# A change to a kernel

A Trainium2 kernel in raw Bass. Each change is traced through the code before it is run; then its result is given, and at the end why.

## The inputs

From the reference program:

~~~python
D_MODEL = 1024
BATCH = 1
SEQ = 512
DEPTH = 2
DEC_BATCH = 8
DEC_SEQ = 4
PAST_LEN = 2048
PAGE_SIZE = 128
HEAD_DIM = 64
NSA_W = D_MODEL // 2
GM_W = D_MODEL // 4
POOL_W = D_MODEL // 4
MIX_W = NSA_W + GM_W + POOL_W
N_HEADS = NSA_W // HEAD_DIM
N_KV_HEADS = 2
GROUP = N_HEADS // N_KV_HEADS
CMP_STRIDE = 16
CMP_LEN = 2 * CMP_STRIDE
CMP_HID = HEAD_DIM
SLC_BLOCK = 64
SLC_TOPK = 16
WINDOW = 512
WIN_QB = 128
SLC_QC = 32
FORCE_SCORE = 1.0e4
ROPE_THETA = 10000.0
SCALE = HEAD_DIM ** -0.5
GM_HEADS = GM_W // HEAD_DIM
GM_CHUNK = 128
POOL_GROUPS = 4
POOL_GW = POOL_W // POOL_GROUPS
POOL_WINDOWS = (2, 4, 8, 16)
POOL_HIST = max(POOL_WINDOWS) - 1
D_FF = 256 * ((8 * D_MODEL // 3 + 255) // 256)
ALPHA = (2 * DEPTH) ** 0.25
BETA = (8 * DEPTH) ** -0.25
LN_EPS = 1e-5
Q_W = N_HEADS * HEAD_DIM
KV_W = 2 * N_KV_HEADS * HEAD_DIM
GATE_W = 3 * N_HEADS
N_IN = SPLITS[-1] + POOL_W
kernel_name = 'nsa_gmlp_pool_hybrid_step'
~~~

The reference program's inputs, by name, type and shape:

~~~text
x_prompt: float32 [1, 512, 1024]
x_sample: float32 [8, 4, 1024]
cache_kv_cmp: float32 [2, 160, 128, 2, 2, 64]
cache_kv_slc: float32 [2, 160, 128, 2, 2, 64]
state_kv_win: float32 [2, 8, 512, 2, 2, 64]
state_pool: float32 [2, 8, 15, 256]
page_table: int32 [8, 16]
ln_g: float32 [2, 3, 1024]
ln_b: float32 [2, 3, 1024]
ffn_w_in: float32 [2, 2, 1024, 5632]
ffn_w_out: float32 [2, 2, 2816, 1024]
w_in: float32 [2, 1024, 2072]
w_o: float32 [2, 1024, 1024]
cmp_pe: float32 [2, 2, 32, 64]
cmp_w1: float32 [2, 2, 32, 64, 64]
cmp_w2: float32 [2, 2, 64, 64]
gm_ln_g: float32 [2, 256]
gm_ln_b: float32 [2, 256]
gm_ws: float32 [2, 4, 128, 128]
gm_b: float32 [2, 4, 128]
pool_w: float32 [2, 4, 64, 64]
pool_scale: float32 [2, 256]
~~~

## The kernel

This version passes the check below. Parts that the changes do not touch are left out, as marked.

~~~python
import numpy as np
import concourse.bass as bass
from concourse import mybir
from contextlib import ExitStack
F32 = mybir.dt.float32
FR = mybir.dt.float32r
BF16 = mybir.dt.bfloat16
I32 = mybir.dt.int32
ACT = mybir.ActivationFunctionType
ALU = mybir.AluOpType
X = mybir.AxisListType.X
ds = bass.ds
P = 128
DEPTH, D, DFF = 2, 1024, 2816
TP, B, TS = 512, 8, 4
NS = B * TS
T = TP + NS
TH = T // 2
KD, KF = D // P, DFF // P
PAST, PAGE, NPG = 2048, 128, 16
# ... lines 21 to 23 left out
CW, NCH = 352, 6
PJW = CW * NCH
# ... lines 26 to 33 left out
NPHYS = B * NPG * 5 // 4
LOT = 8
NW = 4
NC_S, NC_P = PAST // 16 - 1, TP // 16 - 1
NTOP = 13
WINS = (2, 4, 8, 16)
NWI, NWO, NCR = 50, 22, 18
# ... lines 41 to 56 left out
def at(l, per_layer, n):
    return l * per_layer + n
def build(nc, x_in, wi, wo, cmp_t, slc_k, slc_v, win_k, win_v, win_rows, hist_rows, table, par, consts, tri,
          o_x, o_cmp_p, o_cmp_s, o_slc_p, o_slc_s, o_win_p, o_win_s, o_pool_p, o_pool_s, o_gv):
    ctx = ExitStack()
    sb = lambda n, s, d=F32: ctx.enter_context(nc.sbuf_tensor(n, s, d))
    sem = lambda n: ctx.enter_context(nc.semaphore(n))
    with ctx:
# ... lines 65 to 93 stand in the diff
        TRI = sb("TRI", [P, 2, P], BF16)
        peb = sb("peb", [HD, 2])
        sm = sb("sm", [P, 192])
        pt_sb = sb("pt_sb", [1, B * NPG], I32)
        PS = ctx.enter_context(nc.psum_tensor("PS", [P, 8, 512], F32))
        cat = R[:, :].rearrange("p (k t) -> p k t", k=KD)
# ... lines 100 to 105 left out
        sil = Z[:, 0:2 * T].rearrange("p (a h t) -> p a h t", a=2, h=2)
        sq = Z[:, 0:T]
        mu, rs = Z[:, 2 * T:3 * T], Z[:, 3 * T:4 * T]
        ysum, qsum = Z[:, 4 * T:5 * T], Z[:, 5 * T:6 * T]
        WOF = WO[:, :, :].rearrange("p a n -> p (a n)")
# ... lines 111 to 129 left out
        pooled = Z[:, 0:2 * T].rearrange("p (a t) -> p a t", a=2)
# ... lines 131 to 145 left out
        x_loaded, par_loaded, tab_loaded = sem("x_loaded"), sem("par_loaded"), sem("tab_loaded")
        con_loaded = sem("con_loaded")
        wi_full = [sem("wi_full0"), sem("wi_full1")]
        wo_full = [sem("wo_full0"), sem("wo_full1")]
        cr_full = [sem("cr_full0"), sem("cr_full1")]
        wi_done, wo_done, cr_freed = sem("wi_done"), sem("wo_done"), sem("cr_freed")
        sil_ready, gu_freed = sem("sil_ready"), sem("gu_freed")
        y_ready, y_added, sq_ready = sem("y_ready"), sem("y_added"), sem("sq_ready")
        sums_ready, stats_ready, var_ready, std_ready = (sem("sums_ready"), sem("stats_ready"), sem("var_ready"),
                                                         sem("std_ready"))
        xn_ready, x_ready = sem("xn_ready"), sem("x_ready")
        pj_ready, pj_freed, acts_done = sem("pj_ready"), sem("pj_freed"), sem("acts_done")
        rope_ready, gvar_ready, gstd_ready, gv_ready = (sem("rope_ready"), sem("gvar_ready"), sem("gstd_ready"),
                                                        sem("gv_ready"))
        tr_ready, tr_freed = sem("tr_ready"), sem("tr_freed")
        pe_ready, peb_ready = sem("pe_ready"), sem("peb_ready")
        cm_ready, cm_freed, hp_ready, hid_ready = sem("cm_ready"), sem("cm_freed"), sem("hp_ready"), sem("hid_ready")
        w2_ready, kc_ready = sem("w2_ready"), sem("kc_ready")
        sm_pe, sm_dve, sm_act, sm_toact = sem("sm_pe"), sem("sm_dve"), sem("sm_act"), sem("sm_toact")
        sk_ready, sk_freed = sem("sk_ready"), sem("sk_freed")
        cp_pe, cp_dve, cp_act, cp_toact = sem("cp_pe"), sem("cp_dve"), sem("cp_act"), sem("cp_toact")
        sc_ready, nm_ready, p_ready, pt_ready = sem("sc_ready"), sem("nm_ready"), sem("p_ready"), sem("pt_ready")
        weighted = sem("weighted")
        ptc_ready, pv_done, o_freed = sem("ptc_ready"), sem("pv_done"), sem("o_freed")
        gm_ready, gm_done = sem("gm_ready"), sem("gm_done")
        pd_ready, pd_done, pl_ready, pl_done = sem("pd_ready"), sem("pd_done"), sem("pl_ready"), sem("pl_done")
        ct_ready, ct_done = sem("ct_ready"), sem("ct_done")
        stored, out_stored = sem("stored"), sem("out_stored")
# ... lines 174 to 179 stand in the diff
            eng.sem_inc(waited, 1)
        NST = 14
        block = ctx.enter_context(nc.Block())
        @block.sync
        def _(sp):
            def load_wi(l, s, p):
                sp.wait_ge(wi_done, at(l, NWI, s + 1))
                sp.dma_start(WI[:, p, :, :], wi[ds(l * NWI + s, 1), :, :].rearrange("o p (k n) -> p (o k) n", k=16)
                             ).then_inc(wi_full[p], 16)
            def load_wo(l, s, p):
                sp.wait_ge(wo_done, at(l, NWO, s + 1))
                sp.dma_start(WO[:, p, :], wo[ds(l * NWO + s, 1), :, :].rearrange("o p n -> p (o n)")
                             ).then_inc(wo_full[p], 16)
            def ffn_in(l, bi):
                with sp.Fori(0, KF // 2) as i:
                    for p in range(2):
                        load_wi(l, bi + 2 * i + p, p)
            def ffn_out(l, bo):
                with sp.Fori(0, KD // 2) as i:
                    for p in range(2):
                        load_wo(l, bo + 2 * i + p, p)
            def load_pages(l, first, n, src, p, width):
                with sp.Fori(0, n // LOT) as g:
                    pages = nc.values_load_multi_w_load_instructions(
                        pt_sb[0:1, ds(first + LOT * g, LOT)], engines=[mybir.EngineType.SP],
                        min_val=0, max_val=NPHYS - 1)[1]
                    for j, page in enumerate(pages):
                        sp.dma_start(CR[:, p, ds((LOT * g + j) * width, width)],
                                     src[ds(l * NPHYS + page, 1), :, :].rearrange("o p n -> p (o n)")
# ... lines 209 to 214 left out
            own(sp)
            with sp.Fori(0, DEPTH) as l:
# ... lines 217 to 220 left out
                own(sp)
                with sp.Fori(0, B // 2) as i:
                    for p in range(2):
# ... lines 224 to 226 left out
                        own(sp)
                        load_pages(l, b * NPG, NPG, cmp_t, p, 256)
                with sp.Fori(0, NCH // 2) as i:
                    for p in range(2):
                        load_wo(l, KD + 2 * i + p, p)
                sp.wait_ge(wo_done, at(l, NWO, KD + NCH + 2))
                own(sp)
                def load_pairs(first, src):
                    with sp.Fori(0, B // 4) as i:
                        for p in range(2):
                            sp.wait_ge(cr_freed, at(l, NCR, first + 1 + 2 * i + p))
                            own(sp)
                            load_pages(l, (2 * i + p) * 2 * NPG, 2 * NPG, src, p, 128)
                load_pairs(B, slc_k)
                for p, src in ((0, win_k), (1, win_v)):
                    sp.wait_ge(cr_freed, at(l, NCR, B + 4 + p + 1))
                    sp.dma_start(CR[:, p, :], src[ds(l, 1), :, :].rearrange("o p n -> p (o n)")
                                 ).then_inc(cr_full[p], 16)
                load_pairs(B + 6, slc_v)
                with sp.Fori(0, 2) as i:
# ... lines 247 to 249 left out
                ffn_out(l, KD + NCH)
            sp.wait_ge(x_ready, 24 * DEPTH + 8 + 1)
            sp.dma_start(o_x, x[:, :, :]).then_inc(out_stored, 16)
            sp.wait_ge(out_stored, 16)
        @block.gpsimd
# ... lines 255 to 261 stand in the diff
            pool.drain().then_inc(set_up, 1)
            def low_wi(n, p):
                pool.wait_ge(wi_rounded, n)
                nc.gpsimd.tensor_tensor(wi_lo[:, p, :, :], WI[:, p, :, :], wi_hi[:, p, :, :].bitcast(F32),
# ... lines 266 to 272 stand in the diff
                    pool.wait_ge(x_ready, n + k)
                    nc.gpsimd.tensor_tensor(xs[:, 1, k, :], x[:, k, :], xs[:, 0, k, :].bitcast(F32),
                                            ALU.subtract).then_inc(x_split, 1)
            pool.sem_inc(wi_split, 1)
            low_x(2)
            with pool.Fori(0, DEPTH) as l:
                pool.wait_ge(x_ready, at(l, 24, 8 + 1))
                own(pool)
                pool.dma_start(PR[:, :], par[ds(l, 1), :, :].rearrange("o p n -> p (o n)")).then_inc(par_loaded, 16)
                low_wi(at(l, 2 * KF, 2), 1)
# ... lines 283 to 294 stand in the diff
                pool.dma_start(lw(o_pool_p, "o s n -> (o s) n"), pj[P - 15:P, NT - 1, C_P:C_P + 256]).then_inc(stored, 16)
                ops = lw(o_pool_s, "o b s n -> (o b) s n")
                pool.dma_start(ops[:, 0:11, :], lw(hist_rows, "o b s n -> (o b) s n")[:, 4:15, :]).then_inc(stored, 16)
                pool.dma_start(lw(o_pool_s, "o b s n -> (o b) s n")[:, 11:15, :],
# ... lines 299 to 302 left out
                own(pool)
                for i, (op, os) in enumerate(((o_cmp_p, o_cmp_s), (o_slc_p, o_slc_s), (o_win_p, None))):
                    c0 = C_KV + 256 * i
                    pool.dma_start(op[ds(l, 1)].rearrange("o (t p) n -> p (o t) n", p=P),
# ... lines 307 to 312 left out
                own(pool)
                pool.dma_start(lw(o_gv, "o s n -> (o s) n"), pj[0:NS, NT, C_V:C_V + 256]).then_inc(stored, 16)
                low_wi(at(l, 2 * KF, KF + 1), 0)
                low_x(at(l, 24, 16 + 2))
                low_wi(at(l, 2 * KF, KF + 2), 1)
# ... lines 318 to 323 stand in the diff
        def _(pe):
            def mm(out, lhsT, rhs, start, stop):
                return nc.tensor.matmul(out, lhsT, rhs, start=start, stop=stop, skip_group_check=True)
            def three(out, ws, xk, first, last):
                for n, (i, j) in enumerate(((0, 0), (0, 1), (1, 0))):
                    r = mm(out, ws[i], xk[j], first and n == 0, last and n == 2)
                return r
            def ffn_in(l, f, bi, x_at):
                if f == 0:
                    pe.wait_ge(first_split, at(l, 1, 1))
                    own(pe)
                with pe.Fori(0, KF // 2) as i:
                    for p in range(2):
                        pe.wait_ge(wi_split, at(l, 2 * KF - 1, KF * f + p + 1) + 2 * i)
                        pe.wait_ge(gu_freed, at(l, 44, 22 * f + p + 1) + 2 * i)
                        for side in range(2):
                            for k in range(KD):
                                if p == 0 and side == 0:
                                    pe.wait_ge(x_split, at(l, 24, x_at + k + 1))
                                for a in range(2):
                                    last = three(PS[:, 4 * p + 2 * side + a, 0:TH],
                                                 [w[:, p, 8 * side + k, :] for w in (wi_hi, wi_lo)],
# ... lines 346 to 351 stand in the diff
                with pe.Fori(0, KD // 2) as i:
                    for p in range(2):
                        pe.wait_ge(wo_full[p], 16 * (at(l, NWO // 2, bo // 2 + 1) + i))
                        pe.wait_ge(y_added, at(l, 24, y0 + p + 1) + 2 * i)
                        if beside:
                            beside(i, p, 0)
                        for k in range(KF):
                            for a in range(2):
                                last = mm(PS[:, 2 * p + a, 0:TH], WO[:, p, k * P:(k + 1) * P],
                                          h[:, k, a * TH:(a + 1) * TH], k == 0, k == KF - 1)
                        last.then_inc(wo_done, 1)
                        if beside:
                            beside(i, p, 1)
            def ln_stats(l, s):
                pe.wait_ge(sums_ready, at(l, 3, s + 1))
                for i, src in enumerate((ysum, qsum)):
                    for a in range(2):
                        last = mm(PS[:, 4 + 2 * i + a, 0:TH], ones, src[:, a * TH:(a + 1) * TH], True, True)
                last.then_inc(stats_ready, 1)
# ... lines 371 to 377 stand in the diff
                                if p == 0 and t == 0:
# ... lines 379 to 385 stand in the diff
            def rows_to_cols(l):
                pe.wait_ge(pj_freed, at(l, 30, 30 + 5))
                pe.wait_ge(rope_ready, at(l, 5, 5))
                own(pe)
                for u in range(10):
                    pe.wait_ge(tr_freed, at(l, 10, u + 1))
                    if u >= 8:
                        own(pe)
# ... lines 394 to 424 left out
            def compressed(base, v, n):
# ... lines 426 to 428 left out
                own(pe)
# ... lines 430 to 435 left out
            def compress_pe(l):
                pe.wait_ge(wi_full[0], 16 * at(l, NWI // 2, KF // 2 + 1))
                pe.wait_ge(par_loaded, 16 * at(l, 1, 1))
                pe.wait_ge(gu_freed, at(l, 44, 22 + 2))
# ... lines 440 to 447 left out
            def compress_beside(l):
                def beside(i, p, after):
# ... lines 450 to 452 left out
                    for v in (2 * p, 2 * p + 1):
                        if after:
                            compressed(base, v, NC_S)
# ... lines 456 to 469 left out
            def cmp_scores(l):
                pe.wait_ge(sk_freed, at(l, 8, 4 + 2))
                own(pe)
                for b in range(B):
                    last = mm(PS[0:NC_S, 6, b * 32:(b + 1) * 32], kcT[:, b, :], Qblk[:, b, :, :, :], b == 0, True)
                last.then_inc(sm_pe, 1)
            def cmp_turn(l):
                pe.wait_ge(sm_dve, at(l, 18, 1))
                for a in range(2):
                    last = nc.tensor.transpose(PS[:, 7, a * NC_S:(a + 1) * NC_S], S[0:NC_S, a * P:(a + 1) * P],
                                               ident[0:NC_S, 0:NC_S])
                last.then_inc(sm_pe, 1)
            def cmp_turn_back(l):
                pe.wait_ge(sm_dve, at(l, 18, 2))
                for a in range(2):
                    last = nc.tensor.transpose(PS[0:NC_S, 6, a * P:(a + 1) * P],
                                               S[:, 256 + a * NC_S:256 + (a + 1) * NC_S], ident)
# ... lines 487 to 659 left out
            def pooling(l):
# ... lines 661 to 664 left out
                def means(g):
                    c0, bank = C_P + g * HD, 5 - g % 2 * 3
                    if g == 1:
                        pe.wait_ge(gm_done, at(l, 5, 5))
                        own(pe)
# ... lines 670 to 683 left out
                for g in range(4):
# ... lines 685 to 689 left out
                    own(pe)
                    for a in range(2):
                        last = mm(PS[0:HD, (7, 4)[a], 0:TH], pw[:, g, :],
                                  pooled[0:HD, g % 2, a * TH:(a + 1) * TH], True, True)
# ... lines 694 to 707 left out
            def mixer_out(l):
                pe.wait_ge(ct_done, at(l, 3, 3))
                pe.wait_ge(pl_done, at(l, 4, 4))
                own(pe)
                with pe.Fori(0, 2) as i:
                    for p in range(2):
                        pe.wait_ge(wi_full[p], 16 * (at(l, NWI // 2, (KF + 2) // 2 + 1) + i))
                        for q in range(2):
                            pe.wait_ge(y_added, at(l, 24, 8 + 2 * p + q + 1) + 4 * i)
                            for k in range(KD):
                                for a in range(2):
                                    last = mm(PS[:, 2 * q + a, 0:TH], WI[:, p, 8 * q + k, :],
                                              cat[:, k, a * TH:(a + 1) * TH], k == 0, k == KD - 1)
# ... lines 721 to 724 left out
            pe.sem_inc(wo_done, 2)
# ... lines 726 to 729 left out
            own(pe)
            with pe.Fori(0, DEPTH) as l:
                ffn_in(l, 0, 0, 0)
                compress_pe(l)
                ffn_out(l, 0, 0, 0, compress_beside(l))
# ... lines 735 to 753 left out
                give_back(l)
                gating(l)
                pooling(l)
                turn_rows(l)
# ... lines 758 to 764 stand in the diff
            def af(out, in_, func, **kw):
                return nc.scalar.activation(out, in_, func, **kw)
# ... lines 767 to 775 stand in the diff
                    act.wait_ge(gu_freed, at(l, 44, 22 * f + p + 1) + 2 * i)
                    af(sil[:, p, :, :], PS[:, 4 * p:4 * p + 2, 0:TH], ACT.Silu).then_inc(sil_ready, 1)
                with act.Fori(0, KF // 2 - 1) as i:
# ... lines 779 to 786 stand in the diff
                        if beside:
                            beside(i, p)
                        act.wait_ge(y_added, at(l, 24, 8 * s + p + 3) + 2 * i)
                        af(sq, x[:, ds(2 * i + p, 1), :].rearrange("p o t -> p (o t)"), ACT.Square)\
                            .then_inc(sq_ready, 1)
            def ln(l, s):
                act.wait_ge(var_ready, at(l, 3, s + 1))
                af(rs, rs, ACT.Sqrt, bias=cst("eps")).then_inc(std_ready, 1)
                act.wait_ge(par_loaded, 16 * at(l, 1, 1))
                for k in range(KD):
                    act.wait_ge(xn_ready, at(l, 24, 8 * s + k + 1))
                    af(xs[:, 0, k, :], x[:, k, :], ACT.Identity, bias=lnp[:, s, 1, k:k + 1],
                       scale=lnp[:, s, 0, k:k + 1])
                    act.drain()
                    af(x[:, k, :], x[:, k, :], ACT.Identity, bias=lnp[:, s, 1, k:k + 1],
                       scale=lnp[:, s, 0, k:k + 1]).then_inc(x_ready, 1)
            def project(l):
                def take(i, p):
                    for t in range(5):
                        r = ROWS[t]
                        act.wait_ge(pj_ready, at(l, 30, 5 * p + t + 1) + 10 * i)
                        af(pj[0:r, t, ds(2 * CW * i + CW * p, CW)], PS[0:r, t, 0:CW], ACT.Copy)\
                            .then_inc(pj_freed, 1)
# ... lines 810 to 816 stand in the diff
                for r, ts in ((P, slice(0, NT)), (NS, slice(NT, 5))):
                    af(pj[0:r, ts, C_GT:C_GT + 24], pj[0:r, ts, C_GT:C_GT + 24], ACT.Sigmoid)
                for r, ts in ((P, slice(0, NT)), (NS, slice(NT, 5))):
                    last = af(pj[0:r, ts, C_U:C_U + 512], pj[0:r, ts, C_U:C_U + 512], ACT.Gelu_apprx_tanh)
                last.then_inc(acts_done, 1)
            def gelu(base, v, n):
                act.wait_ge(hp_ready, base + v + 1)
                act.wait_ge(w2_ready, base + v + 1)
                af(hidb[:, 2 + v % 2, :, 0:n], hidb[:, 0, :, 0:n], ACT.Gelu_apprx_tanh,
                   bias=peb[:, v % 2:v % 2 + 1]).then_inc(hid_ready, 1)
            def compress_pe(l):
                act.wait_ge(pe_ready, at(l, 1, 1))
                af(peb[:, :], PS[0:HD, 7, 0:2], ACT.Copy)
                act.drain().then_inc(peb_ready, 1)
            def compress_beside(l):
                def beside(i, p):
                    for v in (2 * p, 2 * p + 1):
                        gelu(at(l, 18, 0) + 4 * i, v, NC_S)
                return beside
            def cmp_exp(l):
                act.wait_ge(sm_toact, at(l, 4, 2))
                for a in range(2):
                    last = af(S[:, 256 + a * NC_S:256 + (a + 1) * NC_S], PS[:, 7, a * NC_S:(a + 1) * NC_S], ACT.Exp,
                              bias=s2[:, 2 + a:3 + a], scale=SCALE, accum_out=s2[:, 4 + a:5 + a])
                last.then_inc(sm_act, 1)
            def cols_exp(l, scores, k):
                act.wait_ge(sm_toact, at(l, 4, k))
                af(scores, scores, ACT.Exp, scale=SCALE)
                af(snew, snew, ACT.Exp, scale=SCALE).then_inc(sm_act, 1)
            def key_scores(l, j):
                for q in range(2):
                    b = 2 * j + q
                    act.wait_ge(sk_ready, at(l, 8, b + 1))
                    af(R[:, 0:4096].rearrange("p (c n) -> p c n", c=NPG)[:, :, b * 32:b * 32 + 32],
                       PS[:, 6 + q, :].rearrange("p (c n) -> p c n", c=NPG), ACT.Copy).then_inc(sk_freed, 1)
            def prompt_compressed(l):
                act.wait_ge(sm_toact, at(l, 4, 1))
                af(cp_rows, cp_rows, ACT.Exp, scale=SCALE).then_inc(sm_act, 1)
                key_scores(l, 0)
            def prompt_attention(l):
                def turned(u):
# ... lines 858 to 862 left out
                    af(ptbuf[:, w % 2, 0:t + 1, u % 2 * P:(u % 2 + 1) * P],
                       PS[:, 2 + u % 2, 0:n].rearrange("p (c n) -> p c n", n=P), ACT.Copy).then_inc(ptc_ready, 1)
                for u in range(64 + 3):
                    if u >= 3:
                        turned(u - 3)
                    if u < 64:
# ... lines 869 to 872 left out
                        af(pbuf[:, u % 3, 0:n], PS[:, u % 2, 0:n], ACT.Exp, bias=nmx[:, u:u + 1], scale=SCALE,
# ... lines 874 to 883 left out
            def pooling(l):
                for g in range(4):
                    act.wait_ge(pl_ready, at(l, 4, g + 1))
                    for a in range(2):
                        last = af(cat[g % 2 * HD:g % 2 * HD + HD, 6 + g // 2, a * TH:(a + 1) * TH],
                                  PS[0:HD, (7, 4)[a], 0:TH], ACT.Copy, scale=prm("ps", HD)[:, g:g + 1])
# ... lines 890 to 894 left out
            for k in range(KD):
                af(xs[:, 0, k, :], x[:, k, :], ACT.Copy).then_inc(x_ready, 1)
            with act.Fori(0, DEPTH) as l:
                round_wi(l, 0, 0, 0)
                round_wi(l, 0, 1, 0)
# ... lines 900 to 908 stand in the diff
                af(grs, gmv[:, :, 1], ACT.Sqrt, bias=cst("eps")).then_inc(gstd_ready, 1)
                for v in range(2):
                    gelu(at(l, 18, 16), v, NC_P)
                prompt_compressed(l)
                prompt_attention(l)
                pooling(l)
                squares(l, 1)
                round_wi(l, KF + 6, 0, 0)
# ... lines 917 to 923 stand in the diff
            V = nc.vector
            def settle():
                dve.drain()
            def tt(out, a, b, op):
                return V.tensor_tensor(out, a, b, op)
            def ffn_in(l, f):
                if f == 0:
                    dve.wait_ge(wi_rounded, at(l, 2 * KF, 1))
                    tt(wi_lo[:, 0, :, :], WI[:, 0, :, :], wi_hi[:, 0, :, :].bitcast(F32), ALU.subtract)\
                        .then_inc(first_split, 1)
                with dve.Fori(0, KF // 2) as i:
                    for p in range(2):
                        dve.wait_ge(sil_ready, at(l, 44, 22 * f + p + 1) + 2 * i)
# ... lines 937 to 942 stand in the diff
                settle()
                with dve.Fori(0, KD // 2) as i:
                    for p in range(2):
                        if beside:
                            beside(i, p, 0)
                        if s == 1:
                            dve.wait_ge(y_ready, at(l, KD, p + 1) + 2 * i)
                        else:
                            dve.wait_ge(wo_done, at(l, NWO, (KD + NCH) * (s // 2) + p + 3) + 2 * i)
                        xk = x[:, ds(2 * i + p, 1), :].rearrange("p o t -> p (o t)")
                        V.scalar_tensor_tensor(xk.rearrange("p (a t) -> p a t", a=2),
                                               xk.rearrange("p (a t) -> p a t", a=2), ALPHA,
                                               PS[:, 2 * p:2 * p + 2, 0:TH], ALU.mult, ALU.add)
                        dve.drain().then_inc(y_added, 1)
                        tt(ysum, ysum, xk, ALU.add)
                        dve.wait_ge(sq_ready, at(l, 24, 8 * s + p + 1) + 2 * i)
                        tt(qsum, qsum, sq, ALU.add)
# ... lines 960 to 963 left out
            def ln(l, s):
                h2 = lambda a: a.rearrange("p (a t) -> p a t", a=2)
                dve.wait_ge(stats_ready, at(l, 3, s + 1))
                V.tensor_scalar(h2(mu), PS[:, 4:6, 0:TH], 1.0 / D, None, ALU.mult)
                settle()
                tt(rs, mu, mu, ALU.mult)
                settle()
                V.scalar_tensor_tensor(h2(rs), PS[:, 6:8, 0:TH], 1.0 / D, h2(rs), ALU.mult, ALU.subtract)\
# ... lines 972 to 974 left out
                for k in range(KD):
                    tt(x[:, k, :], x[:, k, :], mu, ALU.subtract)
                    settle()
                    tt(x[:, k, :], x[:, k, :], rs, ALU.mult).then_inc(xn_ready, 1)
            def rope(l):
                dve.wait_ge(pj_freed, at(l, 30, 5 * -(-C_GT // CW) + 5))
                for t in range(5):
# ... lines 982 to 989 left out
                    for src, o, n in parts:
                        for tab, buf in ((cos, ta), (sin, tb)):
                            cs = tab[0:r, t, :].rearrange("p (o d) -> p o d", o=1).to_broadcast([r, 2 * n, 32])
                            tt(buf[:, o:o + n * HD].rearrange("p (m d) -> p m d", d=32),
                               src.rearrange("p n a d -> p (n a) d"), cs, ALU.mult)
                    settle()
                    for src, o, n in parts:
                        a = ta[:, o:o + n * HD].rearrange("p (n a d) -> p n a d", n=n, a=2)
                        b = tb[:, o:o + n * HD].rearrange("p (n a d) -> p n a d", n=n, a=2)
                        tt(src[:, :, 0, :], a[:, :, 0, :], b[:, :, 1, :], ALU.subtract)
                        last = tt(src[:, :, 1, :], a[:, :, 1, :], b[:, :, 0, :], ALU.add)
                    last.then_inc(rope_ready, 1)
            def gv_norm(l):
# ... lines 1003 to 1005 left out
                for hh in range(4):
                    tt(ws[:, hh, :], ws[:, hh, :], cst("tril"), ALU.mult)
                    tt(wss[:, hh, :], wss[:, hh, :], cst("trils", NS), ALU.mult)
# ... lines 1009 to 1019 left out
                for t in range(5):
                    r = ROWS[t]
                    v = pj[0:r, t, C_V:C_V + 256]
                    V.tensor_scalar(v, v, gmv[0:r, t, 0:1], grs[0:r, t:t + 1], ALU.subtract, ALU.mult)
                settle()
                for op, o in ((ALU.mult, 0), (ALU.add, 256)):
                    for t in range(5):
                        r = ROWS[t]
                        v = pj[0:r, t, C_V:C_V + 256]
                        tt(v, v, prm("gmgb", r)[:, o:o + 256], op)
# ... lines 1030 to 1104 left out
            def col_maxima(l, sc, n, k):
                V.tensor_reduce(colx, sc.rearrange("p (c r) -> p r c", c=n), X, ALU.max)
                settle()
                tt(colx[0:NS, :], colx[0:NS, :], snew, ALU.max).then_inc(sm_dve, 1)
# ... lines 1109 to 1123 left out
            def col_sums(l, sc, n, k):
# ... lines 1125 to 1127 left out
                tt(colx[0:NS, :], colx[0:NS, :], snew, ALU.add).then_inc(sm_dve, 1)
# ... lines 1129 to 1132 left out
            def cmp_scores(l):
                dve.wait_ge(sm_pe, at(l, 17, 1))
                V.tensor_copy(S[0:NC_S, 0:256], PS[0:NC_S, 6, 0:256]).then_inc(sm_dve, 1)
# ... lines 1136 to 1241 left out
            def prompt_compressed(l):
# ... lines 1243 to 1272 left out
                tt(sc, sc, mb(), ALU.mult).then_inc(cp_dve, 1)
# ... lines 1274 to 1282 left out
            def prompt_attention(l, pieces):
# ... lines 1284 to 1299 left out
                def take(i):
                    t, g = i // 4, i % 4
                    dve.wait_ge(pv_done, at(l, 32, 2 * i + 2))
                    for kv in range(2):
                        s = slice(kv * HD, kv * HD + HD)
                        o = pj[s, t, g * P:(g + 1) * P]
                        tt(o, o, PS[s, 4, kv * P:(kv + 1) * P], ALU.add)
# ... lines 1307 to 1319 left out
            def gating(l):
                for t in range(5):
# ... lines 1322 to 1326 left out
                    tt(tmp, PS[0:r, t, 0:256].rearrange("p (h d) -> p h d", h=4), b, ALU.add)
                    settle()
                    u = pj[0:r, t, C_U:C_U + 256]
                    tt(u, u, Z[0:r, 1088:1344], ALU.mult).then_inc(gm_done, 1)
                    settle()
            def pooling(l):
                for g in range(4):
# ... lines 1334 to 1338 left out
                    V.tensor_copy(pooled[0:HD, g % 2, TP:T], PS[0:HD, bank + 1, 0:NS])
                    dve.drain().then_inc(pd_done, 1)
            def turn_rows(l):
                dve.wait_ge(ct_ready, at(l, 3, 1))
                V.tensor_copy(cat[:, 0:4, TP:T], PS[:, 0, 0:4 * NS].rearrange("p (k n) -> p k n", k=4))
                dve.drain().then_inc(ct_done, 1)
                for k in range(2):
                    dve.wait_ge(ct_ready, at(l, 3, k + 2))
                    V.tensor_copy(cat[:, 4 + k, 0:TP], PS[:, 2 - 2 * k, :])
                    V.tensor_copy(cat[:, 4 + k, TP:T], PS[:, 3 - 2 * k, 0:NS])
                    dve.drain().then_inc(ct_done, 1)
            for s, n in ((gu_freed, 2), (y_added, 2), (pj_freed, 5), (tr_freed, 2), (cm_freed, 2), (kc_ready, 2)):
# ... lines 1351 to 1354 left out
            own(dve)
            with dve.Fori(0, DEPTH) as l:
# ... lines 1357 to 1381 left out
                turn_rows(l)
                add_y(l, 1)
                ln(l, 1)
# ... lines 1385 to 1390 stand in the diff
    f = np.float32
    c = np.zeros((P, NCONST), f)
    def put(n, a):
# ... lines 1394 to 1427 left out
def kernel(**inputs):
# ... lines 1429 to 1435 left out
    arr = {"x_in": tok.T.reshape(KD, P, T).transpose(1, 0, 2)}
    wi = np.zeros((L, NWI, P, 16, P), f)
    win = a["ffn_w_in"].reshape(L, 2, KD, P, 2, KF, P).transpose(0, 1, 5, 3, 4, 2, 6).reshape(L, 2, KF, P, 16, P)
# ... lines 1439 to 1444 left out
    wi[:, KF + 2:KF + 6] = a["w_o"][:, order].reshape(L, KD, P, 4, 2, P).transpose(0, 3, 2, 4, 1, 5).reshape(L, 4, P, 16, P)
    arr["wi"] = wi.reshape(L * NWI, P, 2048)
    wo = np.zeros((L, NWO, P, KF * P), f)
    wout = a["ffn_w_out"].reshape(L, 2, KF, P, KD, P).transpose(0, 1, 4, 3, 2, 5).reshape(L, 2, KD, P, KF * P)
    wo[:, 0:KD], wo[:, KD + NCH:] = wout[:, 0], wout[:, 1]
# ... lines 1450 to 1452 left out
    wo[:, KD:KD + NCH] = wm.reshape(L, KD, P, NCH, CW).transpose(0, 3, 2, 1, 4).reshape(L, NCH, P, KF * P)
    arr["wo"] = wo.reshape(L * NWO, P, KF * P)
# ... lines 1455 to 1460 left out
    wst = a["state_kv_win"].reshape(L, B, 512, 2, P)
    arr["win_k"] = wst[:, :, :, 0].transpose(0, 3, 1, 2).reshape(L, P, 4096)
    arr["win_v"] = wst[:, :, :, 1].reshape(L, B * NW, P, P).transpose(0, 2, 1, 3).reshape(L, P, 4096)
    arr["win_rows"] = wst.reshape(L, B, 512, 256)
    arr["hist_rows"] = a["state_pool"]
    arr["table"] = a["page_table"].reshape(1, B * NPG).astype(np.int32)
# ... lines 1467 to 1470 left out
    put("ln", np.stack([a["ln_g"], a["ln_b"]], 2).reshape(L, 3, 2, KD, P).transpose(0, 4, 1, 2, 3))
# ... lines 1472 to 1474 left out
    wss = np.zeros((L, B, TS, 4, B, TS), f)
    for b in range(B):
        wss[:, b, :, :, b, :] = a["gm_ws"][:, :, :TS, :TS].transpose(0, 3, 1, 2)
    put("wss", wss.reshape(L, NS, P))
    put("gmbs", np.tile(a["gm_b"][:, :, :TS].transpose(0, 2, 1), (1, B, 1)))
# ... lines 1480 to 1483 left out
    put("hist", a["state_pool"].reshape(L, B * 15, 256))
# ... lines 1485 to 1488 left out
    outs = {"o_x": (P, KD, T), "o_cmp_p": (L, TP, 256), "o_cmp_s": (L, NS, 256), "o_slc_p": (L, TP, 256),
            "o_slc_s": (L, NS, 256), "o_win_p": (L, TP, 256), "o_win_s": (L, B, 512, 256),
# ... lines 1491 to 1507 left out
~~~

## The check

Each version is built for the chip and then run in the instruction-level simulator with its race detector on. The run must end, and the outputs must be finite and agree with the reference within bounds. A version can fail by a data race, a semaphore race, a deadlock, NaN or inf, wrong values, a read of memory that it has not written, or a refusal by the build. The simulator fills memory that was never written with NaN and refuses most reads of bytes that still belong to an earlier tile.

## Change 1, to the kernel above

~~~diff
--- before.py
+++ after.py
@@ -65,29 +65,36 @@
         x = sb("x", [P, KD, T])
         N_R, N_Q, N_K, N_C = KD * T, 4 * TP, 2 * TP, 2 * 4096
         at_m = -(-nc.sbuf_base // 32) * 32
-        M = sb("M", [P, N_R + N_Q + N_K + N_C + P - NS])
+        N_KC, N_VC, N_OT = B * NC_S, B * P, 3 * 4 * NS
+        AT_KC = N_R + N_Q + N_K + N_C + P - NS
+        M = sb("M", [P, AT_KC + N_KC + N_VC + N_OT])
         R = M[:, 0:N_R]
         at_wi = -(-nc.sbuf_base // 32) * 32
         WI = sb("WI", [P, 2, 16, P])
         at_wo = -(-nc.sbuf_base // 32) * 32
         WO = sb("WO", [P, 2, KF * P])
+        at_h = -(-nc.sbuf_base // 32) * 32
         H = sb("H", [P, KF * T])
         qT = M[:, N_R:N_R + N_Q].rearrange("p (g t) -> p g t", g=4)
         kT = M[:, N_R + N_Q:N_R + N_Q + N_K].rearrange("p (a t) -> p a t", a=2)
         CR = M[:, N_R + N_Q + N_K:N_R + N_Q + N_K + N_C].rearrange("p (a n) -> p a n", a=2)
         XS = N_R + N_Q + N_K + N_C - 2 * KD * T
+        kcT = M[:, AT_KC:AT_KC + N_KC].rearrange("p (b n) -> p b n", b=B)
+        vc = M[:, AT_KC + N_KC:AT_KC + N_KC + N_VC].rearrange("p (b n) -> p b n", b=B)
+        OT = M[:, AT_KC + N_KC + N_VC:].rearrange("p (r g n) -> p r g n", r=3, g=4)
         over = nc.alloc_sbuf_tensor_at
         wi_hi = over("wi_hi", [P, 2, 16, P], FR, offset=at_m)
-        wo_hi = over("wo_hi", [P, 2, KF * P], FR, offset=at_m)
+        wo_hi = [over("wo_hi%d" % p, [P, KF * P], FR, offset=at_m + 4 * (XS - (p + 1) * KF * P)) for p in range(2)]
+        KH = KF - 2
+        h_hi = over("h_hi", [P, KH, T], FR, offset=at_m + 4 * XS)
+        h_hi_last = over("h_hi_last", [P, KF - KH, T], FR, offset=at_m)
+        h_lo = over("h_lo", [P, KF, T], FR, offset=at_h)
         wi_lo = over("wi_lo", [P, 2, 16, P], FR, offset=at_wi)
         wo_lo = over("wo_lo", [P, 2, KF * P], FR, offset=at_wo)
         xs_flat = over("xs", [P, 2 * KD * T + P - NS], FR, offset=at_m + 4 * XS)
         xs = xs_flat[:, 0:2 * KD * T].rearrange("p (a k t) -> p a k t", a=2, k=KD)
         Qblk = sb("Qblk", [P, B, 2, TS, 4])
-        kcT = sb("kcT", [P, B, NC_S])
-        vc = sb("vc", [P, B, P])
         hidb = sb("hidb", [HD, 4, 2, P])
-        OT = sb("OT", [P, 3, 4, NS])
         Z = sb("Z", [P, 3264])
         C = sb("C", [P, NCONST])
         PR = sb("PR", [P, NPAR])
@@ -174,6 +181,7 @@
         set_up = sem("set_up")
         wi_rounded, wi_split = sem("wi_rounded"), sem("wi_split")
         wo_rounded, wo_split = sem("wo_rounded"), sem("wo_split")
+        h_rounded, h_split = sem("h_rounded"), sem("h_split")
         x_split, first_split = sem("x_split"), sem("first_split")
         waited = sem("waited")
         def own(eng):
@@ -255,7 +263,6 @@
         def _(pool):
             nc.gpsimd.memset(Qblk[:, :, :, :, :], 0.0)
             nc.gpsimd.memset(gmv[:, :, :], 1.0)
-            nc.gpsimd.memset(vc[:, :, :], 0.0)
             nc.gpsimd.memset(pad, 0.0)
             pool.drain()
             nc.gpsimd.tensor_tensor(xs_flat[:, 2 * KD * T:2 * KD * T + P - NS], pad, pad, ALU.subtract)
@@ -266,7 +273,7 @@
                                         ALU.subtract).then_inc(wi_split, 1)
             def low_wo(n, p):
                 pool.wait_ge(wo_rounded, n)
-                nc.gpsimd.tensor_tensor(wo_lo[:, p, :], WO[:, p, :], wo_hi[:, p, :].bitcast(F32),
+                nc.gpsimd.tensor_tensor(wo_lo[:, p, :], WO[:, p, :], wo_hi[p][:, :].bitcast(F32),
                                         ALU.subtract).then_inc(wo_split, 1)
             def low_x(n):
                 for k in range(KD):
@@ -283,12 +290,12 @@
                 with pool.Fori(0, KF // 2 - 1) as i:
                     for p in range(2):
                         low_wi(at(l, 2 * KF, p + 3) + 2 * i, p)
-                low_wo(at(l, NCH, 1), 0)
+                low_wo(at(l, NCH + KD, 1), 0)
                 low_x(at(l, 24, 8 + 2))
-                low_wo(at(l, NCH, 2), 1)
+                low_wo(at(l, NCH + KD, 2), 1)
                 with pool.Fori(0, NCH // 2 - 1) as i:
                     for p in range(2):
-                        low_wo(at(l, NCH, p + 3) + 2 * i, p)
+                        low_wo(at(l, NCH + KD, p + 3) + 2 * i, p)
                 pool.wait_ge(pj_freed, at(l, 30, 30 + 5))
                 own(pool)
                 lw = lambda t, n: t[ds(l, 1)].rearrange(n)
@@ -318,6 +325,9 @@
                 with pool.Fori(0, KF // 2 - 1) as i:
                     for p in range(2):
                         low_wi(at(l, 2 * KF, KF + p + 3) + 2 * i, p)
+                with pool.Fori(0, KD // 2) as i:
+                    for p in range(2):
+                        low_wo(at(l, NCH + KD, NCH + p + 1) + 2 * i, p)
                 low_x(at(l, 24, 24 + 2))
             pool.wait_ge(stored, 16 * 11 * DEPTH)
         @block.tensor
@@ -346,6 +356,22 @@
                                                  [xs[:, part, k, a * TH:(a + 1) * TH] for part in range(2)],
                                                  k == 0, k == KD - 1)
                         last.then_inc(wi_done, 1)
+            def ffn_out_3(l, bo, y0):
+                with pe.Fori(0, KD // 2) as i:
+                    for p in range(2):
+                        pe.wait_ge(wo_split, at(l, NCH + KD, NCH + p + 1) + 2 * i)
+                        pe.wait_ge(y_added, at(l, 24, y0 + p + 1) + 2 * i)
+                        own(pe)
+                        for k in range(KF):
+                            hi = h_hi[:, k, :] if k < KH else h_hi_last[:, k - KH, :]
+                            if p == 0 and k % 2 == 0:
+                                pe.wait_ge(h_split, at(l, KF // 2, k // 2 + 1))
+                            for a in range(2):
+                                last = three(PS[:, 2 * p + a, 0:TH],
+                                             [w[:, k * P:(k + 1) * P] for w in (wo_hi[p], wo_lo[:, p, :])],
+                                             [hi[:, a * TH:(a + 1) * TH], h_lo[:, k, a * TH:(a + 1) * TH]],
+                                             k == 0, k == KF - 1)
+                        last.then_inc(wo_done, 1)
             def ffn_out(l, f, bo, y0, beside=None):
                 pe.wait_ge(gu_freed, at(l, 44, 22 * (f + 1) + 2))
                 own(pe)
@@ -371,7 +397,7 @@
             def project(l):
                 with pe.Fori(0, NCH // 2) as i:
                     for p in range(2):
-                        pe.wait_ge(wo_split, at(l, NCH, p + 1) + 2 * i)
+                        pe.wait_ge(wo_split, at(l, NCH + KD, p + 1) + 2 * i)
                         for t in range(5):
                             pe.wait_ge(pj_freed, at(l, 30, 5 * p + t + 1) + 10 * i)
                             for k in range(KD):
@@ -379,7 +405,7 @@
                                     pe.wait_ge(x_split, at(l, 24, 8 + k + 1))
                                 last = three(PS[:, t, 0:CW],
                                              [xs_flat[:, o:o + P] for o in (k * T + t * P, (KD + k) * T + t * P)],
-                                             [w[:, p, k * CW:(k + 1) * CW] for w in (wo_hi, wo_lo)],
+                                             [w[:, k * CW:(k + 1) * CW] for w in (wo_hi[p], wo_lo[:, p, :])],
                                              k == 0, k == KD - 1)
                             last.then_inc(pj_ready, 1)
                         pe.drain().then_inc(wo_done, 1)
@@ -758,7 +784,7 @@
                 mixer_out(l)
                 ln_stats(l, 1)
                 ffn_in(l, 1, KF + 6, 16)
-                ffn_out(l, 1, KD + NCH, 16)
+                ffn_out_3(l, KD + NCH, 16)
                 ln_stats(l, 2)
         @block.scalar
         def _(act):
@@ -767,9 +793,9 @@
             def round_wi(l, bi, p, i):
                 act.wait_ge(wi_full[p], 16 * (at(l, NWI // 2, bi // 2 + 1) + i))
                 af(wi_hi[:, p, :, :], WI[:, p, :, :], ACT.Copy).then_inc(wi_rounded, 1)
-            def round_wo(l, p, i):
-                act.wait_ge(wo_full[p], 16 * (at(l, NWO // 2, KD // 2 + 1) + i))
-                af(wo_hi[:, p, :], WO[:, p, :], ACT.Copy).then_inc(wo_rounded, 1)
+            def round_wo(l, bo, p, i):
+                act.wait_ge(wo_full[p], 16 * (at(l, NWO // 2, bo // 2 + 1) + i))
+                af(wo_hi[p][:, :], WO[:, p, :], ACT.Copy).then_inc(wo_rounded, 1)
             def ffn_in(l, f, bi):
                 def silu(i, p):
                     act.wait_ge(wi_done, at(l, NWI, (KF + 6) * f + p + 3) + 2 * i)
@@ -779,8 +805,31 @@
                     for p in range(2):
                         silu(i, p)
                         round_wi(l, bi, p, i + 1)
+                silu(KF // 2 - 1, 0)
+                if f == 1:
+                    round_wo(l, KD + NCH, 0, 0)
+                silu(KF // 2 - 1, 1)
+            def round_h(l):
+                def pair(i):
+                    act.wait_ge(gu_freed, at(l, 44, KF + 2 + 2) + 2 * i)
+                    af(h_hi[:, ds(2 * i, 2), :], h[:, ds(2 * i, 2), :], ACT.Copy).then_inc(h_rounded, 1)
+                with act.Fori(0, KH // 4) as i:
+                    pair(i)
+                round_wo(l, KD + NCH, 1, 0)
+                with act.Fori(KH // 4, KH // 2) as i:
+                    pair(i)
+                act.wait_ge(gu_freed, at(l, 44, 2 * KF + 2))
+                af(h_hi_last[:, :, :], h[:, KH:KF, :], ACT.Copy).then_inc(h_rounded, 1)
+            def squares_3(l):
+                def square(i, p):
+                    act.wait_ge(y_added, at(l, 24, 16 + p + 3) + 2 * i)
+                    af(sq, x[:, ds(2 * i + p, 1), :].rearrange("p o t -> p (o t)"), ACT.Square).then_inc(sq_ready, 1)
+                with act.Fori(0, KD // 2 - 1) as i:
+                    for p in range(2):
+                        square(i, p)
+                        round_wo(l, KD + NCH, p, i + 1)
                 for p in range(2):
-                    silu(KF // 2 - 1, p)
+                    square(KD // 2 - 1, p)
             def squares(l, s, beside=None):
                 with act.Fori(0, KD // 2) as i:
                     for p in range(2):
@@ -810,7 +859,7 @@
                 with act.Fori(0, NCH // 2 - 1) as i:
                     for p in range(2):
                         take(i, p)
-                        round_wo(l, p, i + 1)
+                        round_wo(l, KD, p, i + 1)
                 for p in range(2):
                     take(NCH // 2 - 1, p)
                 act.drain()
@@ -900,9 +949,9 @@
                 ffn_in(l, 0, 0)
                 compress_pe(l)
                 squares(l, 0, compress_beside(l))
-                round_wo(l, 0, 0)
+                round_wo(l, KD, 0, 0)
                 ln(l, 0)
-                round_wo(l, 1, 0)
+                round_wo(l, KD, 1, 0)
                 project(l)
                 act.wait_ge(gvar_ready, at(l, 1, 1))
                 act.wait_ge(con_loaded, 32)
@@ -917,7 +966,8 @@
                 ln(l, 1)
                 round_wi(l, KF + 6, 1, 0)
                 ffn_in(l, 1, KF + 6)
-                squares(l, 2)
+                round_h(l)
+                squares_3(l)
                 ln(l, 2)
         @block.vector
         def _(dve):
@@ -937,6 +987,13 @@
                         V.scalar_tensor_tensor(h[:, ds(2 * i + p, 1), :].rearrange("p o (a t) -> p (o a) t", a=2),
                                                sil[:, p, :, :], 0.5, PS[:, 4 * p + 2:4 * p + 4, 0:TH],
                                                ALU.mult, ALU.mult).then_inc(gu_freed, 1)
+            def low_h(l):
+                with dve.Fori(0, KH // 2) as i:
+                    dve.wait_ge(h_rounded, at(l, KF // 2, 1) + i)
+                    tt(h_lo[:, ds(2 * i, 2), :], h[:, ds(2 * i, 2), :], h_hi[:, ds(2 * i, 2), :].bitcast(F32),
+                       ALU.subtract).then_inc(h_split, 1)
+                dve.wait_ge(h_rounded, at(l, KF // 2, KF // 2))
+                tt(h_lo[:, KH:KF, :], h[:, KH:KF, :], h_hi_last[:, :, :].bitcast(F32), ALU.subtract).then_inc(h_split, 1)
             def add_y(l, s, beside=None):
                 V.memset(ysum, 0.0)
                 V.memset(qsum, 0.0)
@@ -1385,6 +1442,7 @@
                 dve.wait_ge(stored, 16 * at(l, 11, 11))
                 own(dve)
                 ffn_in(l, 1)
+                low_h(l)
                 add_y(l, 2)
                 ln(l, 2)
 def constants():
~~~

### Trace

1. The diff in order.
- Allocation: `kcT`, `vc` and `OT` become slices at the end of `M`. `wo_hi` becomes two tensors ending at `XS`. New overlays are `h_hi`, `h_hi_last` and `h_lo` (on `H`).
- Two new semaphores, `h_rounded` and `h_split`.
- Pool: the `vc` memset goes; `low_wo` uses `wo_hi[p]`; its counts go from 6 to 14 per layer; eight more `low_wo` calls follow the second `low_wi` loop.
- PE: `ffn_out_3` (banks 0-3) replaces the second `ffn_out`; `project` has new counts and names.
- ACT: `round_wo` takes `bo`; new `round_h` and `squares_3`; one `round_wo` sits between the last two silus.
- DVE: `low_h` stands before `add_y(l, 2)`.

2. Addresses, in floats of `M`.
- N_R = 4352, N_Q = 2048, N_K = 1024, N_C = 8192, pad 96, so AT_KC = 15712.
- kcT (1016) is 15712..16728, vc (1024) is 16728..17752, OT (384) is 17752..18136.
- XS = 15616 - 8704 = 6912. `wo_hi[0]` is 4096..6912 and `wo_hi[1]` 1280..4096.
- `h_hi` is 20*544 = 10880, so 6912..17792: it covers xs, pad, kcT, vc and 40 floats of OT, and stays below 18136.
- `h_hi_last` is 0..1088, clear of `wo_hi[1]`. `wi_hi` is 0..4096.
- The three moved tensors only change place, so SBUF hardly grows.

3. Does `h_hi` overwrite xs while PE reads it? `pair(0)` waits only for gu_freed 26, which is early in the second FFN. On ACT it follows `silu(KF // 2 - 1, 1)`, which waits wi_done 28+1+3+20 = 52 in layer 0. With 2 initial increments and 50 slots, 52 is the last slot's last matmul. All reads of xs and `wi_hi` are therefore complete, and `wo_hi[1]` and `h_hi_last` may also overwrite `wi_hi`.

4. The early `round_wo(l, KD + NCH, 0, 0)` runs while PE may still be on slot 49. It writes 4096..6912, which touches neither `wi_hi` nor xs. The `cat` reader in R (4096..4352) is `mixer_out`, before `ffn_in` on PE.

5. Can that wait hang? It needs wo_full[0] = 16*8. Loads 14 and 15 need wo_done 15 and 16, available after slots 12 and 13. On SP, any preceding wi load of slot 49 needs wi_done 50, i.e. slot 47. PE's last slot needs its split weight, whose rounding was issued in the loop, and a gate two tiles back. No cycle arises.

6. `h_rounded`: pair i waits 26+2i. Initial 2, 22 from the first FFN and 2i+2 from this one give 26+2i, so both tiles are written. i = 0..4, then `round_wo`, then 5..9, then the last at 46. That is 11 increments. `low_h` waits 1+i for i = 0..9, then 11; h_split also gets 11. Layer 1 adds 11 in both. PE at k = 0, 10, 20 waits 1, 6, 11. The constants agree.

7. `h_lo` lies on `h`. DVE subtracts elementwise in place after ACT has read that pair. PE reads `h_lo` only after h_split, and `h_hi` was written earlier in the same chain. Each k is covered: 0..19 by `h_hi`, 20 and 21 by `h_hi_last`.

8. `ffn_out` used to wait gu_freed 46 before banks 0-3; that wait is missing in `ffn_out_3`. Could PE write bank 0 while a silu or gate reads it? Its first matmul waits h_split 1. That comes from a DVE instruction behind all 22 gates in the strict FIFO, whose next op does not start before the pipe empties (the Trainium skill's VectorE page). The gates had waited for the silus. Banks 0-3 are free.

9. `wo` counters. Project uses 1..6 and `ffn_out_3` 7..14: first 7, middle (i=1, p=1) 10, last 14. Rounding gives 6 in project, then 1+1+6 = 14. Reuse of `wo_hi[0]`: `square(0, 0)` waits y_added 19 = 2+16+1, so the tile was added after wo_done and PE has finished with it. The following wo_full wait covers the load, which itself needs wo_done 17. Pool's in-place `wo_lo` precedes the matmul and so the next load. The last `square` calls round nothing more.

10. `add_y(l, 2)` waits wo_done 17+2i, unchanged, as PE still increments once per tile. PE tile t needs y_added 17+t: tiles 0 and 1 pass at 18, tile 2 needs 19. `sq` is rewritten only after the next y_added drain, behind the DVE's `qsum` read.

11. `wo_hi` in project now spans 1280..6912 instead of 0..5632. Is 5632..6912 alive then? It holds qT and kT, built after project in `rows_to_cols`, which waits all 30 takes. `rope` starts earlier and writes `ta` and `tb`, whose places are left out. The seen lines show no conflict.

12. After `ffn_out_3`, `ln(l, 2)` on ACT rewrites xs over `h_hi`. It waits var_ready, behind stats_ready, behind PE's later matmuls, and MATMULs complete in program order. `round_wi` of the next layer comes after that. The writes of kcT, vc and OT in layer 1 lie further behind.

13. The pad zeros are lost after layer 0. Project at t = 4, k = 7 low reads them as 96 extra stationary columns. Those feed rows 32..127 of bank 4, while `take` reads `ROWS[4]` rows (32 by the `NS` slices). The values are finite and rounded, so harmless.

14. `vc` loses its memset. Row 127 is outside NC_S = 127, so a reader over all 128 partitions would meet NaN in layer 0. The readers are left out. The printed companions (`kcT` scores into `PS[0:NC_S...]`, `S[0:NC_S...]`, the turn back to `PS[0:NC_S...]`) keep to 127 rows; nothing printed reads row 127.

15. Operands: the PE takes float32r for both sides. `h_hi` is written by ACT, `h_lo` by DVE and `wo_lo` by Pool, each under its FR name; Pool touches only SBUF. Width 272 fits a bank. About 80 semaphores stay below the 256 on the core, of which some are reserved.

16. No fault is found on the printed lines. The riskiest access is `h_hi` over xs, closed by the wi_done wait of the last silu. What remains is the unseen `vc` reader and the unseen places of `ta` and `tb`. The forecast is a pass.

Verdict before the run: it passes the check (chance of passing: 80 in 100).

### Result

The version read memory that it had not written, or went out of bounds.

~~~text
RuntimeError: Attempt to read data for sbuf tensor xs_57 (id: 19) accessed memory that's potentially conflicting with
  - h_hi_52 (line 89, 
~~~

## Trying a fix

The message says that a read through `xs` meets bytes that the simulator still holds for `h_hi`; it is cut after "line 89", so the reading instruction is not shown. `h_hi` covers floats 6912..17792 of `M`, and the pad of `xs_flat` is 15616..15712. Pool writes that pad once, before the layers. `round_h` of layer 0 overwrites it; `ln(l, 2)` and `low_x` then rewrite only 6912..15616. In layer 1 `project`, at t = 4, k = 7, low part, reads 32 columns of `xs` and the 96 of the pad. Step 13 saw this and called it harmless, judging values and not ownership. The new `h_hi` set it off. The pad must be rewritten through `xs_flat` after the `h_hi` readers and before `project`. ACT in `ln(l, 2)` already has that order, and the stationary operand keeps its 128 columns.

~~~diff
--- before.py
+++ after.py
@@ -845,4 +845,6 @@
                 for k in range(KD):
                     act.wait_ge(xn_ready, at(l, 24, 8 * s + k + 1))
+                    if s == 2 and k == 0:
+                        af(xs_flat[:, 2 * KD * T:2 * KD * T + P - NS], x[:, 0, 0:P - NS], ACT.Copy, scale=0.0)
                     af(xs[:, 0, k, :], x[:, k, :], ACT.Identity, bias=lnp[:, s, 1, k:k + 1],
                        scale=lnp[:, s, 0, k:k + 1])
~~~

ACT rewrites the 96 columns with zeros after the same waits that let it overwrite `h_hi` with `xs`. The `act.drain()` of k = 0 precedes the `x_ready` increment on which `low_x`, and so `project`, depends. The source `x[:, 0, :]` is finite and stable after `xn_ready`. No count and no space changes. The remaining risk is a second fault in layer 1, above all an unseen reader of row 127 of `vc`; a pass is likely. Chance of passing: 82 in 100.

The patched version passed the check.

The run confirms that rewriting the pad in `ln(l, 2)` ends the refusal and that no second fault fails this check; the patched version was not run on a chip. The patch ends the refused read: `project` again reads zeros written through `xs_flat`. By the code it only satisfies the check, because `take` leaves out the rows of bank 4 that the pad feeds, with or without the patch. It costs one ACT instruction per layer and gives up no part of the change. The same write in `ln(l, 0)`, also ahead of `project`, is another place, untested.

## Why change 1 failed

The deciding rule is the check's own: most reads of bytes that still belong to another tile, a matmul's stationary operand among them, are refused, whatever becomes of the result. Before the change `wi_hi` and `wo_hi` ended below the pad, so one write before the loop served both layers.

On a chip the stale columns would be finite stationary columns feeding only rows 32 to 127 of bank 4, which `take` leaves out. Only the checker objects, by the code; not run on a chip.

The trace in hindsight. Step 13 closed with "The values are finite and rounded, so harmless". That weighed only the arithmetic. Step 2 had already listed the pad under `h_hi`, and the only pad write stood before `pool.Fori(0, DEPTH)`. These two facts decide the case. Step 16 carried the error on: its "No fault is found on the printed lines" was wrong, because the pad write, the overlay and the read in `project` are all printed.

Step 8 leaned too far on the VectorE page of the Trainium skill, which also says that a next op that is not held starts earlier, and that the flush does not make a read after a write safe. The patched version keeps the wait on `h_split` as it was, and the check raised no objection to it; that is no proof of step 8's reasoning.

Step 14's doubt over the `vc` memset did not show: the patched version lacks it too and passed.

To carry over. When a new overlay covers bytes of a buffer that is read again later, check that every byte of each such read is first written again through that buffer, even where the result is discarded. A constant tail written once before a loop is easily missed. Harmless arithmetic does not make the read legal for this checker.
